# A change to a kernel

A Trainium2 kernel in raw Bass. Each change is traced through the code before it is run; then its result is given, and at the end why.

## The inputs

From the reference program:

~~~python
D_MODEL = 1024
BATCH = 1
SEQ = 256
DEPTH = 2
GRID_W = 64
CTX_LEN = 256
N_MIXERS = 2
N_ATTN_LAYERS = (DEPTH + 1) // 2
N_POOL_LAYERS = DEPTH // 2
N_MOD = 6
N_HEADS = 8
HEAD_DIM = 64
V_DIM = 2 * HEAD_DIM
ROPE_THETA = 10000.0
Q_BLOCK = 128
POOL_WINDOWS = (2, 4, 8, 16)
N_POOL_GROUPS = 4
POOL_GROUP_DIM = D_MODEL // N_POOL_GROUPS
N_EXPERTS = 32
N_EXPERT_GROUPS = 4
EXPERTS_PER_GROUP = N_EXPERTS // N_EXPERT_GROUPS
TOP_K = 2
D_EXPERT = D_MODEL // 2
MOE_BLOCK = 256
NORM_EPS = 1e-6
kernel_name = 'hybrid_diffattn_pool_moe_dit'
_drawn_inputs = setup_inputs
def setup_inputs(seed: int = 0) -> dict:
    key = jax.random.key(seed)
    ks = jax.random.split(key, 26)
    f32 = jnp.float32
    D = D_MODEL
    G = POOL_GROUP_DIM
    def nrm(k, shape, scale):
        return jax.random.normal(k, shape, f32) * scale
    return {
        'x': nrm(ks[0], (BATCH, SEQ, D), 1.0),
        'c': nrm(ks[1], (BATCH, D), 1.0),
        'ctx': nrm(ks[2], (BATCH, CTX_LEN, D), 1.0),
        'c_ctx': nrm(ks[3], (D,), 1.0),
        'ada_w': nrm(ks[4], (DEPTH, D, N_MOD * D), 0.5 * D ** -0.5),
        'ada_b': nrm(ks[5], (DEPTH, N_MOD * D), 0.01),
        'norm1_g': 1.0 + nrm(ks[6], (DEPTH, D), 0.05),
        'norm2_g': 1.0 + nrm(ks[7], (DEPTH, D), 0.05),
        'attn_w_in': nrm(ks[8], (N_ATTN_LAYERS, D, 3 * D), D ** -0.5),
        'attn_w_out': nrm(ks[9], (N_ATTN_LAYERS, N_HEADS * V_DIM, D), (N_HEADS * V_DIM) ** -0.5),
        'attn_q_gain': 1.0 + nrm(ks[10], (N_ATTN_LAYERS, HEAD_DIM), 0.05),
        'attn_k_gain': 1.0 + nrm(ks[11], (N_ATTN_LAYERS, HEAD_DIM), 0.05),
        'attn_lq1': nrm(ks[12], (N_ATTN_LAYERS, HEAD_DIM), 0.1),
        'attn_lk1': nrm(ks[13], (N_ATTN_LAYERS, HEAD_DIM), 0.1),
        'attn_lq2': nrm(ks[14], (N_ATTN_LAYERS, HEAD_DIM), 0.1),
        'attn_lk2': nrm(ks[15], (N_ATTN_LAYERS, HEAD_DIM), 0.1),
        'attn_sub_gain': 1.0 + nrm(ks[16], (N_ATTN_LAYERS, V_DIM), 0.05),
        'pool_w_in': nrm(ks[17], (N_POOL_LAYERS, D, D), D ** -0.5),
        'pool_w_group': nrm(ks[18], (N_POOL_LAYERS, N_POOL_GROUPS, G, G), G ** -0.5),
        'pool_scale': 1.0 + nrm(ks[19], (N_POOL_LAYERS, D), 0.1),
        'pool_w_out': nrm(ks[20], (N_POOL_LAYERS, D, D), D ** -0.5),
        'router_w': nrm(ks[21], (D, N_EXPERTS), D ** -0.5),
        'router_b': nrm(ks[22], (N_EXPERTS,), 0.01),
        'moe_w_gate': nrm(ks[23], (DEPTH, N_EXPERTS, D, D_EXPERT), D ** -0.5),
        'moe_w_up': nrm(ks[24], (DEPTH, N_EXPERTS, D, D_EXPERT), D ** -0.5),
        'moe_w_down': nrm(ks[25], (DEPTH, N_EXPERTS, D_EXPERT, D), D_EXPERT ** -0.5),
    }
def setup_inputs(seed=0):
    import zlib
    import numpy as np
    out = dict(_drawn_inputs(seed))
    spreads = {}
    factors = {'attn_q_gain': 5.665, 'attn_lq2': 8.0, 'router_b': 3.139}
    for name, (base, spread) in spreads.items():
        noise = np.random.default_rng([zlib.crc32(name.encode()), seed]).standard_normal(out[name].shape)
        drawn = base * np.exp(spread * noise) if base else spread * noise
        out[name] = jnp.asarray(drawn.astype(out[name].dtype))
    for name, factor in factors.items():
        out[name] = (out[name] * factor).astype(out[name].dtype)
    return out
~~~

## The kernel

This version passes the check below. Parts that the changes do not touch are left out, as marked.

~~~python
import math
from contextlib import ExitStack
import numpy as np
import concourse.bass as bass
from concourse import mybir
F32 = mybir.dt.float32
BF16 = mybir.dt.bfloat16
I32 = mybir.dt.int32
ALU = mybir.AluOpType
ACT = mybir.ActivationFunctionType
AX = mybir.AxisListType.X
P = 128
D = 1024
KC = D // P
SEQ = 256
NT = SEQ // P
HEADS, HD = 8, 64
EPS = 1e-6
LAM_INIT = 0.8 - 0.6 * math.exp(-0.3 * 0)
SCALE = HD ** -0.5
NE, NG, PER_G = 32, 4, 8
FF = 512
SLOTS = 64
OVER = (2 * SEQ) // (SLOTS + 1)
PAIR = 2 * SLOTS
BODY = 6
TURNS = NE // BODY
HALF = SEQ
WINDOWS = (2, 4, 8, 16)
PAD = max(WINDOWS) // 2
UP = SEQ + 2 * PAD
C_ID, C_TRI, C_ONES, C_SEL = 0, 128, 256, 384
C_IOTA = 512
C_STACK = C_IOTA + HALF
C_W4 = C_STACK + 32
C_W32 = C_W4 + 4
C_DELTA = C_W32 + 32
N_CONST = C_DELTA + 32
C_DIAG = N_CONST
N_CONST_D = C_DIAG + 16
V_C, V_N1, V_N2, V_PS, V_SUB, V_ADA = 0, 16, 32, 48, 56, 57
N_VEC = V_ADA + 64
R_QG, R_KG, R_LQ, R_RB = 0, 64, 128, 384
N_ROW = 416
OUT_SCALE = 1 - LAM_INIT
PE_BLOCKS = (0, 1, 8, 9, 10, 11)
ADA_AT = {0: 8, 2: 9, 6: 10, 8: 11}
UNIT_LOADS = ((0, 2, 9, 11), (1, 3, 8, 10), ("k", 4, 5, 6, 7))
COL_PARTS = (0, 1, 3, 4)
SPREAD_PARTS = (3, 4)
SPREAD_COLS = [V_N2, V_N2 + 8] + [V_ADA + 8 * (4 * l + q) for l in range(2) for q in (2, 3)]
def constants():
    c = np.zeros((P, N_CONST_D), np.float32)
    r = np.arange(P)
    c[:, C_ID:C_ID + P] = np.eye(P)
    c[:, C_TRI:C_TRI + P] = r[:, None] < r[None, :]
    c[:, C_ONES:C_ONES + P] = 1
# ... lines 58 to 75 left out
def program(nc, x_d, ctx_d, ada_w, ada_b, w_in, w_out, pool_in, pool_grp, pool_out, router_w,
            w_gate, w_up, w_down, vec_d, row_d, const_d, rope_d, inv_n_d, out_d):
    stack = ExitStack()
    with stack:
        def sb(name, n, dt=F32):
            return stack.enter_context(nc.sbuf_tensor(name, [P, n], dt))
        def sem(name):
            return stack.enter_context(nc.semaphore(name))
        ring = sb("ring", 36864)
        X = sb("X", 2048)
        KQH = sb("KQH", 10240)
        KT = KQH[:, 0:4096]
        QT = KQH[:, 4096:6144]
        HT = KQH[:, 6144:10240]
        TMP = sb("TMP", 2048)
# ... lines 91 to 93 left out
        ccols = sb("ccols", KC * 32)
# ... lines 95 to 98 left out
        PS = stack.enter_context(nc.psum_tensor("PS", [P, 8, 512], F32))
        def bank(i, n=1):
            return PS[:, i, :] if n == 1 else PS[:, i:i + n, :].rearrange("p b n -> p (b n)")
        ident = const[:, C_ID:C_ID + P]
        tri = const[:, C_TRI:C_TRI + P]
        ones = const[:, C_ONES:C_ONES + P]
        sel = const[:, C_SEL:C_SEL + P]
        x_sb = X[:, :].rearrange("p (t d) -> p t d", t=NT)
        def unit(i):
            return ring[:, 8192 * i:8192 * (i + 1)].rearrange("p (k n) -> p k n", k=8)
        vals = ring[:, 24576:28672].rearrange("p (t n) -> p t n", t=4)
        work = 28672
        modraw = ring[:, work:work + 1024]
        acc_of = {5: ring[:, work + 3072:work + 4096], 7: ring[:, work + 5120:work + 6144]}
        raw = ring[:, work + 1024:work + 2048]
        sq = ring[:, work + 2048:work + 3072]
        ra = ring[:, work + 3072:work + 4096]
        rb = ring[:, work + 4096:work + 5120]
        qn = ring[:, work + 5120:work + 6144]
        xn0 = ring[:, work + 5120:work + 7168].rearrange("p (t d) -> p t d", t=NT)
        rope_raw = ring[:, work + 7168:work + 7424].rearrange("p (a t d) -> p a t d", a=2, t=NT)
        rows = ring[:, work + 7424:work + 7424 + N_ROW]
        lam_t = ring[:, work + 7840:work + 7968]
# ... lines 122 to 128 left out
        o_sb = ring[:, work + 5120:work + 6144].rearrange("p (b n) -> p b n", b=8)
# ... lines 130 to 153 left out
        part = [rope_g[:, 256 * a:256 * a + 256].rearrange("p (t n) -> p t n", t=NT) for a in range(2)]
# ... lines 155 to 159 left out
        mhalf = sb("mhalf", 16)
        def rt(i, n=64):
            return TMP[:, 64 * i:64 * i + n]
        def t2(ap):
            return ap.rearrange("p (t e) -> p t e", t=NT)
# ... lines 165 to 178 left out
        def ust(b, i, n=1):
            return stat[:, 50 + 10 * b + i:50 + 10 * b + i + n]
        def inv_z(u, m, n=1):
            return stat[:, 2 * (u % 4) + m:2 * (u % 4) + m + n]
        oss, oms = stat[:, 18:34], stat[:, 34:50]
        def col(l, what):
            c = 32 * l + 8 * what
            return cols[:, c:c + 8]
        def bias_col(i):
            l, p = divmod(i, 6)
            c = V_ADA + 8 * (4 * l + COL_PARTS.index(p))
            return vec[:, c:c + 8]
        const_in, rows_in, vec_in, x_in, ctx_in = (sem(n) for n in ("const_in", "rows_in", "vec_in", "x_in", "ctx_in"))
        rw_in, bias0_in, bias1_in = sem("rw_in"), sem("bias0_in"), sem("bias1_in")
        unit_in = [[sem(f"unit_in_{u}_{half}") for half in range(2)] for u in range(3)]
        w_in_s = {n: sem(f"w{n}_in") for n in "vqo"}
        chain = sem("chain")
        zeroed, minus_half, silu_c, lam_sum, lam_exp = (sem(n) for n in ("zeroed", "minus_half", "silu_c", "lam_sum", "lam_exp"))
        ss_ready, ms_ready, pow_done, xn0_ready = (sem(n) for n in ("ss_ready", "ms_ready", "pow_done", "xn0_ready"))
        mod_mm, mod_raw, mod_fin, mod_used, ada_acc = (sem(n) for n in ("mod_mm", "mod_raw", "mod_fin", "mod_used", "ada_acc"))
        xt_x, xt_c, h_x, h_c = (sem(n) for n in ("xt_x", "xt_c", "h_x", "h_c"))
        proj_done, proj_used, sq_ready, qn_ready, kq_tr, kq_in = (sem(n) for n in ("proj_done", "proj_used", "sq_ready", "qn_ready", "kq_tr", "kq_in"))
        scored, max_ready, exp_done, w_ready, w_tr, wT_ready, pv_done, o_ready, on_ready, o_tr, oT_ready = (
            sem(n) for n in ("scored", "max_ready", "exp_done", "w_ready", "w_tr", "wT_ready", "pv_done", "o_ready", "on_ready", "o_tr", "oT_ready"))
        op_done, x_upd, ssn_ready, xn_ready, nt_tr, h2_v, h2_a = (sem(n) for n in ("op_done", "x_upd", "ssn_ready", "xn_ready", "nt_tr", "h2_v", "h2_a"))
        rt_part, rt_sb, rt_logit, lg_ready, lg_exp, rt_sel, rt_cnt, routed = (sem(n) for n in ("rt_part", "rt_sb", "rt_logit", "lg_ready", "lg_exp", "rt_sel", "rt_cnt", "routed"))
        pin_in, pout_in, invn_in, u_done, up_ready, d_ready, y1_done, y1_ready, po_done = (
            sem(n) for n in ("pin_in", "pout_in", "invn_in", "u_done", "up_ready", "d_ready", "y1_done", "y1_ready", "po_done"))
        diag_in, spread_in, spread_mm = sem("diag_in"), sem("spread_in"), sem("spread_mm")
        out_stored, borders = sem("out_stored"), sem("borders")
        class Layer:
            def __init__(self, l):
                self.l = l
                self.gu_in = [sem(f"gu_in{l}_{i}") for i in range(3)]
                self.gu2_in = [sem(f"gu2_in{l}_{i}") for i in range(3)]
                self.gu_half = sem(f"gu_half{l}")
                self.dn_in = [sem(f"dn_in{l}_{i}") for i in range(3)]
                (self.slots_known, self.picked, self.chosen, self.sg_ready, self.xg_done, self.xs_v, self.xs_a, self.xw_ready, self.gu_done,
                 self.silu_done, self.h_ready, self.tr_done, self.t_ready, self.dn_done, self.y_v, self.y_a, self.acc_done) = (
                    sem(f"{n}{l}") for n in ("slots_known", "picked", "chosen", "sg_ready", "xg_done", "xs_v", "xs_a", "xw_ready", "gu_done",
                                             "silu_done", "h_ready", "tr_done", "t_ready", "dn_done", "y_v", "y_a", "acc_done"))
                self.ov_in, self.ov_pe, self.ov_act, self.ov_dve, self.ov_xw = (sem(f"ov_{n}{l}") for n in ("in", "pe", "act", "dve", "xw"))
            def slot(self, e):
                return (e + self.l) % 3
        layers = [Layer(0), Layer(1)]
# ... lines 224 to 226 left out
        def _(sp):
            def rows_of(w, c0, n):
                return w.rearrange("(k p) n -> p k n", p=P)[:, :, c0:c0 + n]
            def load_expert(L, e, s, freed=False):
                for part in range(2):
                    if freed:
                        sp.wait_ge((L.gu_half, L.gu_done)[part], e - 2)
                    for a, w in enumerate((w_gate, w_up)):
                        sp.dma_start(gu_w[s][:, a, 4 * part:4 * part + 4, :],
                                     w[L.l, e].rearrange("(p k) f -> p k f", p=P)[:, 4 * part:4 * part + 4, :]
                                     ).then_inc((L.gu_in, L.gu2_in)[part][s], 16)
                if freed:
                    sp.wait_ge(L.dn_done, e - 2)
                sp.dma_start(dn_rows[s], w_down[L.l, e].rearrange("(a p b) n -> p a b n", a=2, b=2)).then_inc(L.dn_in[s], 16)
            sp.dma_start(vec[:, :], vec_d).then_inc(vec_in, 16)
            sp.dma_start(ctx_sb, ctx_d[0].rearrange("(t p) d -> p t d", p=P)).then_inc(ctx_in, 16)
            sp.dma_start(x_sb, x_d[0].rearrange("(t p) d -> p t d", p=P)).then_inc(x_in, 16)
            def load_ada(i, u):
                for half in range(2):
                    sp.dma_start(unit(u)[:, :, 512 * half:512 * half + 512],
                                 rows_of(ada_w[i // 6], D * (i % 6) + 512 * half, 512)).then_inc(unit_in[u][half], 16)
            def load_rows(i, part, u):
                w = ada_w[i // 6, 512 * part:512 * part + 512, D * (i % 6):D * (i % 6) + D]
                sp.dma_start(unit(u)[:, 4 * part:4 * part + 4, :], w.rearrange("(k p) n -> p k n", p=P)).then_inc(unit_in[u][part], 16)
            load_ada(0, 0)
            load_ada(1, 1)
            for half in range(2):
                sp.dma_start(unit(2)[:, :, 512 * half:512 * half + 512],
                             rows_of(w_in[0], D + 512 * half, 512)).then_inc(unit_in[2][half], 16)
            for i in range(2, 4):
                sp.wait_ge(mod_mm, 2 * i - 2)
                for part in range(2):
                    load_rows(i, part, i % 2)
            sp.wait_ge(ada_acc, 2)
            sp.dma_start(unit(0), rows_of(w_in[0], 2 * D, D)).then_inc(w_in_s["v"], 16)
            sp.wait_ge(ada_acc, 4)
            sp.dma_start(unit(1), rows_of(w_in[0], 0, D)).then_inc(w_in_s["q"], 16)
            for i in range(4, 8):
                for part in range(2):
                    if i == 4:
                        sp.wait_ge(proj_done, 4)
                    else:
                        sp.wait_ge(ada_acc, 2 * (i - 3) + part + 1)
                    load_rows(i, part, 2)
                if i == 5:
                    sp.wait_ge(proj_done, 6)
                    load_ada(8, 1)
            sp.wait_ge(ada_acc, 12)
            sp.dma_start(unit(2), rows_of(w_out[0], 0, D)).then_inc(w_in_s["o"], 16)
            sp.wait_ge(proj_done, 10)
            load_ada(9, 0)
            sp.wait_ge(mod_mm, 6)
            load_ada(10, 1)
            sp.wait_ge(mod_mm, 8)
            load_ada(11, 0)
            L = layers[0]
            sp.wait_ge(mod_mm, 12)
            load_expert(L, 0, 0)
            sp.wait_ge(oT_ready, 4)
            sp.wait_ge(mod_used, 12)
            load_expert(L, 2, 2)
            sp.wait_ge(op_done, 4)
            load_expert(L, 1, 1)
            for L in layers:
                with sp.Fori(0, (NE - 5) // 3) as it:
                    for c in range(3):
# ... lines 293 to 326 left out
        def _(pool):
            nc.gpsimd.memset(mhalf[:, :], -0.5).then_inc(minus_half, 1)
            pool.wait_ge(minus_half, 1)
            def inverse_root(n, ap):
                pool.wait_ge(ms_ready, n + 1)
                nc.gpsimd.tensor_tensor(ap, ap, mhalf[:, 0:ap.shape[1]], ALU.pow).then_inc(pow_done, 1)
            inverse_root(0, ms0[:, 0:2])
            inverse_root(1, ms0[:, 2:4])
            for n in range(6):
                inverse_root(2 + n, msk)
            for g in range(4):
                inverse_root(8 + g, oms[:, 4 * g:4 * g + 4])
            def windows(L):
                def window(e, b):
                    slot0 = pool.value_load(first_slot[0:1, e:e + 1] if isinstance(e, int) else first_slot[0:1, bass.ds(e, 1)],
                                            min_val=0, max_val=2 * SEQ)
                    return nc.gpsimd.tensor_copy(xw[b], KQH[:, bass.ds(slot0 + xd0, 4096)].rearrange("p (k n) -> p k n", k=KC)[:, :, 0:SLOTS])
                pool.wait_ge(L.slots_known, 1)
                pool.wait_ge(L.xs_v, 8)
                pool.wait_ge(L.xs_a, 8)
                for e in (1, 2):
                    window(e, e % 2).then_inc(L.xw_ready, 1)
                with pool.Fori(0, (NE - 3) // 2) as it:
                    for c in range(2):
                        pool.wait_ge(L.gu_done, 2 * it + (2 + c))
                        window(2 * it + (3 + c), (3 + c) % 2).then_inc(L.xw_ready, 1)
                pool.wait_ge(L.gu_done, NE - 2)
                window(NE - 1, (NE - 1) % 2).then_inc(L.xw_ready, 1)
                pool.wait_ge(routed, L.l + 1)
                n_ov = pool.value_load(ov_info[0:1, OVER:OVER + 1], min_val=0, max_val=OVER)
                with pool.If(n_ov > 0):
                    pool.wait_ge(L.gu_done, NE)
                    with pool.Fori(0, OVER) as i:
                        with pool.If(i < n_ov):
                            pool.wait_ge(L.dn_done, NE + i)
                            window(i + NE, 0).then_inc(L.ov_xw, 1)
            inverse_root(12, msn[:, 0:1])
# ... lines 364 to 369 left out
        def _(pe):
            mm, tr = nc.tensor.matmul, nc.tensor.transpose
            def ada_mm(i, u):
                if i == 0:
                    pe.wait_ge(silu_c, 1)
                else:
                    pe.wait_ge(mod_used, i)
                for half in range(2):
                    pe.wait_ge(unit_in[u][half], 16 * UNIT_LOADS[u].index(i) + 16)
                    for c in range(2):
                        for j in range(4):
                            k = 2 * j + c
                            ins = mm(PS[32 * j:32 * j + 32, half, :], ccols[:, 32 * k:32 * k + 32],
                                     unit(u)[:, k, 512 * half:512 * half + 512], start=c == 0, stop=c == 1)
                    ins.then_inc(mod_mm, 1)
            def by_column(i, v, k):
                if i % 6 in SPREAD_PARTS:
                    return v.rearrange("p (q k) -> p k q", k=KC)[:, k, :]
                return v[:, P * k:P * k + P]
            def ada_fin(i):
                if i in PE_BLOCKS:
                    n = PE_BLOCKS.index(i)
                    for half in range(2):
                        pe.wait_ge(mod_raw, 2 * n + (2 if i % 6 in SPREAD_PARTS else half + 1))
                        if i % 6 in COL_PARTS:
                            for k in range(4 * half, 4 * half + 4):
                                ins = tr(PS[:, half, 128 * (k % 4):128 * (k % 4) + 128], by_column(i, modraw, k), ident)
                        else:
                            ins = mm(bank(half), sel, modraw[:, 512 * half:512 * half + 512], start=True, stop=True)
                else:
                    pe.wait_ge(ada_acc, 2 * (i - 1))
                    pe.wait_ge(mod_used, i)
                    acc = acc_of.get(i, modraw)
                    if i % 6 in COL_PARTS:
                        for k in range(KC):
                            ins = mm(PS[:, 0, k:k + 1], by_column(i, acc, k), ones[:, 0:1], start=True, stop=True)
                    else:
                        for half in range(2):
                            ins = mm(bank(half), ones, acc[:, 512 * half:512 * half + 512], start=True, stop=True)
                ins.then_inc(mod_fin, 1)
            pe.wait_ge(const_in, 16)
            pe.wait_ge(spread_in, 1)
# ... lines 412 to 414 left out
            for k in range(KC):
                if k == 0:
                    pe.wait_ge(xn0_ready, 2)
                if k >= 2:
                    pe.wait_ge(h_x, k - 1)
                    pe.wait_ge(h_c, k - 1)
                for t in range(NT):
# ... lines 422 to 430 left out
            def proj(n):
# ... lines 432 to 436 left out
                for half in range(2):
                    if which == "k":
                        pe.wait_ge(unit_in[2][half], 16)
                    for k in range(KC):
                        if n == 0 and half == 0:
                            pe.wait_ge(h_x, KC + k + 1)
                        elif n == 2 and half == 0:
                            pe.wait_ge(h_c, KC + k + 1)
# ... lines 445 to 450 left out
            def kq_transpose(m):
                pe.wait_ge(qn_ready, m + 1)
                if m >= 1:
                    pe.wait_ge(kq_in, m)
                for h in range(HEADS):
                    ins = tr(PS[:, 2 + h // 4, P * (h % 4):P * (h % 4) + P], qn[:, P * h:P * h + P], ident)
                ins.then_inc(kq_tr, 1)
            def scores(u):
                qt, h = divmod(u, HEADS)
                if u >= 2:
                    pe.wait_ge(exp_done, u - 1)
                else:
                    pe.wait_ge(proj_used, 9 + u)
                for m in range(2):
                    half = slice(HD * m, HD * m + HD)
                    ins = mm(bank(4 + 2 * (u % 2) + m), qT[half, h, P * qt:P * qt + P], kT[half, h, :], start=True, stop=True)
                ins.then_inc(scored, 1)
            def turn_outputs(g):
                pe.wait_ge(on_ready, g + 1)
                if g >= 2:
                    pe.wait_ge(mod_used, 12)
                else:
                    pe.wait_ge(wT_ready, 4 * g + 7)
                for j in range(4):
                    ins = tr(PS[:, (2, 2, 0, 1)[g], P * j:P * j + P], o_sb[:, 4 * (g % 2) + j, :], ident)
                ins.then_inc(o_tr, 1)
            for n in range(10):
                if n == 9:
                    pe.wait_ge(kq_in, 6)
                    scores(0)
                proj(n)
                if 1 <= n <= 6:
                    kq_transpose(n - 1)
            scores(1)
            def values_product(u):
                pe.wait_ge(wT_ready, u + 1)
                if u >= 1:
                    pe.wait_ge(o_ready, 2 * u)
                h = u % HEADS
                for c in range(4):
                    ins = mm(PS[:, 3, 0:128], wT[:, u % 2, c, :], vals[:, c, P * h:P * h + P], start=c == 0, stop=c == 3)
                ins.then_inc(pv_done, 1)
            def project_outputs(q):
                for h in range(HEADS):
                    ins = mm(bank(4 + q), oT[:, h, P * (q // 2):P * (q // 2) + P],
                             unit(2)[:, h, 512 * (q % 2):512 * (q % 2) + 512], start=h == 0, stop=h == HEADS - 1)
                ins.then_inc(op_done, 1)
            for u in range(16):
                if u == 15:
                    pe.wait_ge(w_in_s["o"], 16)
                    pe.wait_ge(exp_done, 15)
                    pe.wait_ge(oT_ready, 2)
                    project_outputs(0)
                if u < 14:
                    scores(u + 2)
                pe.wait_ge(w_ready, u + 1)
                if u >= 1:
                    pe.wait_ge(wT_ready, u)
                if u in (7, 11):
                    pe.wait_ge(oT_ready, u // 4)
                for c in range(4):
                    ins = tr(PS[:, 2, P * c:P * c + P], wmix[:, u % 2, P * c:P * c + P], ident)
                ins.then_inc(w_tr, 1)
                if u >= 1:
                    values_product(u - 1)
                if u in (6, 10, 14):
                    turn_outputs((u - 6) // 4)
                if u in ADA_AT:
                    ada_mm(ADA_AT[u], (1, 0, 1, 0)[ADA_AT[u] - 8])
                if u - 1 in ADA_AT:
                    ada_fin(ADA_AT[u - 1])
            values_product(15)
            for q in range(1, 4):
                if q == 2:
                    pe.wait_ge(exp_done, 16)
                    pe.wait_ge(oT_ready, 4)
                project_outputs(q)
                if q == 1:
                    turn_outputs(3)
            def norm_transpose(n):
                pe.wait_ge(xn_ready, 2 * n + 2)
                for k in range(KC):
                    if k >= 4:
                        pe.wait_ge((h2_v, h2_a)[k % 2], 4 * n + (k - 4) // 2 + 1)
                    for t in range(NT):
                        ins = tr(PS[:, 4 + k % 4, P * t:P * t + P], xn[:, t, P * k:P * k + P], ident)
                    ins.then_inc(nt_tr, 1)
                pe.wait_ge(h2_v, 4 * n + 4)
                pe.wait_ge(h2_a, 4 * n + 4)
            def route_products(L):
# ... lines 541 to 557 left out
                mm(PS[:, 2, 64:96], ones, chosen[:, 1, :], start=False, stop=True).then_inc(rt_cnt, 1)
            def accumulate_zero(start, done=None):
                z = ccols[:, :].bitcast(BF16)
                for b in range(4):
                    ins = mm(bank(b), z[:, 0:128], z[:, :], start=start, stop=not start, skip_group_check=True)
                    if done:
                        ins.then_inc(done, 1)
            def gather(half, k):
                b = 4 + k % 4 if half == 0 else (7, 3)[k % 2]
                for t in range(NT):
                    ins = mm(PS[:, b, 0:HALF], xn[:, t, P * k:P * k + P], picked[:, t, :],
                             start=t == 0, stop=t == NT - 1)
                return ins
            def gate_up(s, xs, ks):
                for k in ks:
                    for f in range(2):
                        ins = mm(PS[64 * f:64 * f + 64, 4, :], xs[:, k, 0:SLOTS],
                                 gu_w[s][:, :, k, 256 * f:256 * f + 256], start=k == 0, stop=k == KC - 1)
                return ins
            def transposes(s2):
                if s2 is not None:
                    for t in range(NT):
                        tr(PS[:, 5, P * t:P * t + P], s2[:, t, :], ident)
                for c in range(2):
                    ins = tr(PS[:, 5, 256 + P * c:256 + P * c + P], h_sb[:, P * c:P * c + P], ident)
                return ins
            def down(s):
                for c in range(4):
                    a, b = divmod(c, 2)
                    lhs = t_sb[:, 256 + P * b + 64 * a:256 + P * b + 64 * a + 64]
                    for f in range(2):
                        ins = mm(PS[64 * f:64 * f + 64, 6, :], lhs, dn_w[s][:, c, 512 * f:512 * f + 512],
                                 start=c == 0, stop=c == 3)
                return ins
            def combine():
                for t in range(NT):
                    for f in range(2):
                        mm(bank(2 * t + f), t_sb[:, P * t:P * t + P], y_sb[:, 512 * f:512 * f + 512], start=False, stop=False,
                           skip_group_check=True)
# ... lines 597 to 616 left out
                def step(e, c, it, last=False):
                    n = c + 1
                    pe.wait_ge(L.h_ready, e + 1)
                    if c % 2 == 0:
                        pe.wait_ge(L.sg_ready, 3 * it + (c // 2 + 1))
                    transposes(None if c % 2 else sg).then_inc(L.tr_done, 1)
                    if not last:
                        pe.wait_ge(L.gu_in[L.slot(n)], (2 * it + n // 3) * 32 + 32)
                        pe.wait_ge(L.xw_ready, e + 1)
                        gate_up(L.slot(n), xw[n % 2], range(4)).then_inc(L.gu_half, 1)
                    pe.wait_ge(L.t_ready, e + 1)
                    pe.wait_ge(L.dn_in[L.slot(c)], (2 * it + c // 3) * 16 + 16)
                    if c % 2:
                        pe.wait_ge(L.y_v, e)
                        pe.wait_ge(L.y_a, e)
                    down(L.slot(c)).then_inc(L.dn_done, 1)
                    if not last:
                        pe.wait_ge(L.gu2_in[L.slot(n)], (2 * it + n // 3) * 32 + 32)
                        gate_up(L.slot(n), xw[n % 2], range(4, KC)).then_inc(L.gu_done, 1)
                    if c % 2:
                        pe.wait_ge(L.y_v, e + 1)
                        pe.wait_ge(L.y_a, e + 1)
                        combine()
# ... lines 640 to 694 left out
        def _(act):
            A = nc.scalar.activation
# ... lines 697 to 710 left out
            for t in range(NT):
                act.wait_ge(ss_ready, 2 + t)
                A(sq, x_sb[:, t, :], ACT.Square, accum_out=ss0[:, 2 + t:3 + t]).then_inc(ss_ready, 1)
            def mod_copy(i):
                n = PE_BLOCKS.index(i)
                if i >= 1:
                    act.wait_ge(mod_fin, i)
                for half in range(2):
                    act.wait_ge(mod_mm, 2 * n + half + 1)
                    nc.scalar.copy(modraw[:, 512 * half:512 * half + 512], bank(half)).then_inc(mod_raw, 1)
            for k in range(KC):
                act.wait_ge(xt_c, k + 1)
                nc.scalar.copy(hT[:, k, 256:512], PS[:, 6 + k % 2, 0:256]).then_inc(h_c, 1)
            mod_copy(0)
            mod_copy(1)
            act.wait_ge(mod_used, 2)
            act.wait_ge(h_c, KC)
            for k in range(KC):
# ... lines 729 to 734 left out
            def kq_copy(m):
                act.wait_ge(kq_tr, m + 1)
                src = bank(2, 2).rearrange("p (h t) -> p h t", h=HEADS)
                if m < 4:
                    ins = nc.scalar.copy(kT[:, :, P * m:P * m + P], src)
                else:
                    ins = nc.scalar.copy(qT[:, :, P * (m - 4):P * (m - 4) + P], src)
                ins.then_inc(kq_in, 1)
            def exponentials(u):
                b = u % 2
                act.wait_ge(max_ready, u + 1)
                if u >= 2:
                    act.wait_ge(w_ready, u - 1)
                for m in range(2):
                    ins = A(probs[:, b, m, :], bank(4 + 2 * b + m), ACT.Exp, bias=ust(b, 2 + m),
                            scale=SCALE, accum_out=ust(b, 4 + m))
                ins.then_inc(exp_done, 1)
            def outputs(g):
                act.wait_ge(o_tr, g + 1)
                A(oT[:, 4 * (g % 2):4 * (g % 2) + 4, P * (g // 2):P * (g // 2) + P],
                  bank((2, 2, 0, 1)[g]).rearrange("p (j n) -> p j n", j=4), ACT.Identity,
                  scale=vec[:, V_SUB:V_SUB + 1]).then_inc(oT_ready, 1)
            for n in range(10):
                if n == 9:
                    exponentials(0)
                act.wait_ge(proj_done, n + 1)
                src = bank(4 + 2 * (n % 2), 2)
                if n >= 6:
                    nc.scalar.copy(vals[:, n - 6, :], src).then_inc(proj_used, 1)
                else:
# ... lines 765 to 774 left out
            def output_copy(u):
                act.wait_ge(pv_done, u + 1)
                if u >= 8 and u % 4 == 0:
                    act.wait_ge(o_tr, u // 4 - 1)
                A(o_sb[:, u % 8, :], PS[:, 3, 0:128], ACT.Identity, scale=inv_z(u, 0)).then_inc(o_ready, 1)
                if u >= 1:
                    act.wait_ge(o_ready, 2 * u)
                A(PS[:, 3, 128:256], PS[:, 3, 0:128], ACT.Square, scale=inv_z(u, 0),
                  accum_out=oss[:, u:u + 1]).then_inc(o_ready, 1)
            for u in range(16):
                act.wait_ge(w_tr, u + 1)
                if u >= 2:
                    act.wait_ge(pv_done, u - 1)
                nc.scalar.copy(wT[:, u % 2].rearrange("p c n -> p (c n)"), bank(2)).then_inc(wT_ready, 1)
                if u - 1 in ADA_AT:
                    mod_copy(ADA_AT[u - 1])
                if u < 14:
                    exponentials(u + 2)
                if u >= 1:
                    output_copy(u - 1)
                if u in (6, 10, 14):
                    outputs((u - 6) // 4)
            output_copy(15)
            outputs(3)
            def load_router():
                act.dma_start(rw, router_w.rearrange("(p k) e -> p k e", p=P)).then_inc(rw_in, 16)
            act.wait_ge(scored, 16)
            load_router()
            act.wait_ge(oT_ready, 4)
            act.wait_ge(mod_used, 12)
            def norm_part(n, l, what):
                for t in range(NT):
                    act.wait_ge(x_upd, 4 * n + 2 * t + 2)
                    if n or t:
                        act.wait_ge(ssn_ready, 2 * n + t)
                    A(bank(0, 2), x_sb[:, t, :], ACT.Square, accum_out=ssn[:, t:t + 1]).then_inc(ssn_ready, 1)
                for k in range(1, KC, 2):
                    act.wait_ge(nt_tr, 8 * n + k + 1)
                    A(h2T[:, k, :], PS[:, 4 + k % 4, 0:256], ACT.Identity, bias=col(l, what + 1)[:, k:k + 1],
                      scale=col(l, what)[:, k:k + 1]).then_inc(h2_a, 1)
            def route_part(L):
                act.wait_ge(rt_part, L.l + 1)
                nc.scalar.copy(part_lg, PS[:, 0, 0:256]).then_inc(rt_sb, 1)
                act.wait_ge(lg_ready, L.l + 1)
                A(rt(0), rt(0), ACT.Exp).then_inc(lg_exp, 1)
            def spread(L, half, k):
                b = 4 + k % 4 if half == 0 else (7, 3)[k % 2]
                act.wait_ge(L.xg_done, 8 * half + k + 1)
                A(dense[:, k, HALF * half:HALF * half + HALF], PS[:, b, 0:HALF], ACT.Identity,
                  bias=col(L.l, 3)[:, k:k + 1], scale=col(L.l, 2)[:, k:k + 1]).then_inc(L.xs_a, 1)
            def upper_outputs(second):
                return nc.scalar.copy(y_sb[64 * second:64 * second + 64, 512:1024], PS[64:128, 6, :])
            def experts(L):
# ... lines 828 to 831 left out
                for k in range(1, KC, 2):
                    spread(L, 1, k)
                def step(e, c, last=False):
                    act.wait_ge(L.tr_done, e + 1)
                    a = 256 * (c % 2)
                    nc.scalar.copy(t_sb[:, a:512], PS[:, 5, a:512]).then_inc(L.t_ready, 1)
                    act.wait_ge(L.dn_done, e + 1)
                    upper_outputs(c % 2).then_inc(L.y_a, 1)
                    if not last:
                        act.wait_ge(L.gu_done, e + 2)
                        act.wait_ge(L.h_ready, e + 1)
                        A(silu_sb, PS[:, 4, 0:256], ACT.Silu).then_inc(L.silu_done, 1)
# ... lines 844 to 850 left out
                with act.If(n_ov > 0):
                    with act.Fori(0, OVER) as i:
                        with act.If(i < n_ov):
                            act.wait_ge(L.ov_pe, 2 * i + 1)
                            A(silu_sb, PS[:, 4, 0:256], ACT.Silu).then_inc(L.ov_act, 1)
                            act.wait_ge(L.ov_pe, 2 * i + 2)
                            nc.scalar.copy(t_sb, bank(5)).then_inc(L.ov_act, 1)
                            act.wait_ge(L.dn_done, NE + i + 1)
                            upper_outputs(0).then_inc(L.ov_act, 1)
            norm_part(0, 0, 2)
            route_part(layers[0])
            experts(layers[0])
            act.wait_ge(layers[0].acc_done, 4)
            load_router()
            norm_part(1, 1, 0)
# ... lines 866 to 884 left out
        def _(dve):
            V = nc.vector
            linked = [0]
            def link(ins):
                linked[0] += 1
                ins.then_inc(chain, 1)
                dve.wait_ge(chain, linked[0])
# ... lines 892 to 920 left out
            def mod_use(i):
                l, p = divmod(i, 6)
                dve.wait_ge(mod_fin, i + 1)
                if i:
                    dve.wait_ge(mod_used, i)
                if p not in COL_PARTS:
                    dve.wait_ge((bias0_in, bias1_in)[l], 32)
                    g = gate_row[2 * l + (p == 5)]
                    V.tensor_tensor(g, bank(0, 2), g, ALU.add).then_inc(mod_used, 1)
                    return
                parts = bank(0, 2).rearrange("p (k j m) -> p k j m", k=KC, j=4)
                who = 2 if i < 2 else 1
                if i in PE_BLOCKS:
                    for m in range(who):
                        ins = V.reduce_sum(nt_tmp[:, 8 * m:8 * m + 8], parts[:, :, :, m], AX)
                    link(ins)
                q = COL_PARTS.index(p)
                for m in range(who):
                    to = col(2 if m else l, (1, 0, 3, 2)[q])
                    s = nt_tmp[:, 8 * m:8 * m + 8] if i in PE_BLOCKS else PS[:, 0, 0:8]
                    if q % 2 == 0:
                        ins = V.tensor_tensor(to, s, bias_col(i), ALU.add)
                    else:
                        ins = V.tensor_tensor(nt_tmp[:, 16 + 8 * m:24 + 8 * m], s, bias_col(i), ALU.add)
                if q % 2:
                    link(ins)
                    v0 = (V_N1 if q == 1 else V_N2) + 8 * l
                    for m in range(who):
                        to = col(2 if m else l, (1, 0, 3, 2)[q])
                        ins = V.scalar_tensor_tensor(to, nt_tmp[:, 16 + 8 * m:24 + 8 * m], 1.0, vec[:, v0:v0 + 8], ALU.add, ALU.mult)
                ins.then_inc(mod_used, 1)
# ... lines 952 to 1036 left out
            def maxima(u):
                b = u % 2
                dve.wait_ge(scored, u + 1)
                if u >= 2:
                    dve.wait_ge(w_ready, u - 1)
                link(V.reduce_max(ust(b, 0, 2), PS[:, 4 + 2 * b:6 + 2 * b, :], AX))
                V.tensor_scalar(ust(b, 2, 2), ust(b, 0, 2), -SCALE, None, ALU.mult).then_inc(max_ready, 1)
            def mix(u):
                b = u % 2
                dve.wait_ge(exp_done, u + 1)
                if u >= 4:
                    dve.wait_ge(o_ready, 2 * (u - 3))
                link(V.reciprocal(inv_z(u, 0, 2), ust(b, 4, 2)))
                link(V.tensor_scalar(ust(b, 8), inv_z(u, 1), ust(b, 4), neglam, ALU.mult, ALU.mult))
                if u >= 2:
                    dve.wait_ge(w_tr, u - 1)
                V.scalar_tensor_tensor(wmix[:, b, :], probs[:, b, 1, :], ust(b, 8), probs[:, b, 0, :],
                                       ALU.mult, ALU.add).then_inc(w_ready, 1)
            def squares(g):
                dve.wait_ge(o_ready, 8 * (g + 1))
                V.tensor_scalar(oms[:, 4 * g:4 * g + 4], oss[:, 4 * g:4 * g + 4], OUT_SCALE ** -2 / P, EPS * OUT_SCALE ** -2,
                                ALU.mult, ALU.add).then_inc(ms_ready, 1)
            def normalise(g):
                dve.wait_ge(pow_done, 8 + g + 1)
                o = o_sb[:, 4 * (g % 2):4 * (g % 2) + 4, :]
                V.tensor_tensor(o, o, oms[:, 4 * g:4 * g + 4].unsqueeze(2).broadcast_to([P, 4, P]), ALU.mult).then_inc(on_ready, 1)
            maxima(0)
            mix(0)
            mod_use(7)
            maxima(1)
            for u in range(16):
                if u in (5, 9, 13):
                    squares(u // 4 - 1)
                if u < 14:
                    maxima(u + 2)
                if u < 15:
                    mix(u + 1)
                if u in (5, 9, 13):
                    normalise(u // 4 - 1)
                if u - 1 in ADA_AT:
                    mod_use(ADA_AT[u - 1])
            squares(3)
            normalise(3)
            def residual(g, first, wait):
                for q in range(4):
                    wait(q)
                    if g or q:
                        dve.wait_ge(x_upd, 4 * g + q)
                    half = slice(512 * (q % 2), 512 * (q % 2) + 512)
                    link(V.tensor_tensor(res_t, bank(first + q), gate_row[g][:, half], ALU.mult))
                    xs = x_sb[:, q // 2, half]
                    V.tensor_tensor(xs, xs, res_t, ALU.add).then_inc(x_upd, 1)
            def norm_part(n, l, what):
# ... lines 1090 to 1104 left out
            def across(ap, n=NE):
                return ap.unsqueeze(2).broadcast_to([P, NT, n])
            def row(c, n, m=NT):
                return const[:, c:c + n].unsqueeze(1).broadcast_to([P, m, n])
# ... lines 1109 to 1138 left out
                def g8(ap, tt):
                    return ap[:, tt].unsqueeze(2).broadcast_to([P, NG, PER_G])
                def e4(ap, tt):
                    return ap[:, tt].rearrange("p (g s) -> p g s", g=NG)
# ... lines 1143 to 1148 left out
                def first_largest(v, oh):
                    link(V.reduce_max(v, pm, AX))
                    link(V.tensor_tensor(t, pm, across(v), ALU.is_equal))
                    link(V.tensor_tensor(t, t, row(C_W32, NE), ALU.mult))
                    link(V.reduce_max(tm, t, AX))
                    link(V.tensor_tensor(oh, t, across(tm), ALU.is_equal))
# ... lines 1155 to 1173 left out
            def pick(at):
                for t in range(NT):
                    ins = V.tensor_scalar(part_d[:, t, :], const[:, C_IOTA:C_IOTA + HALF], at[:, t:t + 1], None, ALU.is_equal)
                link(ins)
                for t in range(NT):
                    ins = V.scalar_tensor_tensor(picked[:, t, :], const[:, C_IOTA:C_IOTA + HALF], at[:, 2 + t:3 + t], part_d[:, t, :],
                                                 ALU.is_equal, ALU.add)
                return ins
# ... lines 1182 to 1208 left out
                def tiles(c):
                    return const[:, c:c + OVER].unsqueeze(2).broadcast_to(wide)
# ... lines 1211 to 1223 left out
            def choose(n, g, done, count, ready):
                for a in range(2):
                    for t in range(NT):
                        i = 2 * a + t
                        ins = V.tensor_scalar(part[a][:, t, 0:n], const[:, C_IOTA:C_IOTA + n], pcur[:, i:i + 1],
                                              gate[:, i:i + 1], ALU.is_equal, ALU.mult)
                ins.then_inc(done, 1)
                dve.wait_ge(done, count)
                V.tensor_tensor(g, part[0][:, :, 0:n], part[1][:, :, 0:n], ALU.add).then_inc(ready, 1)
            def spread_v(L, half, k):
                b = 4 + k % 4 if half == 0 else (7, 3)[k % 2]
                dve.wait_ge(L.xg_done, 8 * half + k + 1)
                V.tensor_scalar(dense[:, k, HALF * half:HALF * half + HALF], PS[:, b, 0:HALF],
                                col(L.l, 2)[:, k:k + 1], col(L.l, 3)[:, k:k + 1], ALU.mult, ALU.add).then_inc(L.xs_v, 1)
            def lower_outputs(second):
                return V.tensor_copy(y_sb[64 * second:64 * second + 64, 0:512], PS[0:64, 6, :])
# ... lines 1240 to 1248 left out
                def hidden(n):
                    dve.wait_ge(L.silu_done, n)
                    V.tensor_tensor(h_pairs, silu_sb.rearrange("p (q b) -> p q b", b=2),
                                    PS[:, 4, 256:512].rearrange("p (q b) -> p q b", b=2), ALU.mult).then_inc(L.h_ready, 1)
# ... lines 1253 to 1256 left out
                def step(e, c, it, last=False):
                    if c % 2 == 0 and not isinstance(it, int):
                        V.tensor_scalar(pcur, pcur, -float(PAIR), None, ALU.add).then_inc(L.chosen, 1)
                        g = 3 * it + c // 2
                        dve.wait_ge(L.chosen, 2 * g + 2)
                        dve.wait_ge(L.tr_done, e + 1)
                        choose(PAIR, sg, L.chosen, 2 * g + 3, L.sg_ready)
                    dve.wait_ge(L.dn_done, e + 1)
                    lower_outputs(c % 2).then_inc(L.y_v, 1)
                    if not last:
                        hidden(e + 2)
# ... lines 1268 to 1312 left out
_DIRECT = ["x", "ctx", "ada_w", "ada_b", "attn_w_in", "attn_w_out", "pool_w_in", "pool_w_group", "pool_w_out",
           "router_w", "moe_w_gate", "moe_w_up", "moe_w_down"]
def kernel(**inputs):
# ... lines 1316 to 1318 left out
    def columns(v):
        return v.reshape(-1, KC, P).transpose(2, 0, 1).reshape(P, -1)
# ... lines 1321 to 1329 left out
    args = [nc.dram_tensor(f"in_{n}", v.shape, mybir.dt.from_np(v.dtype), kind="ExternalInput").ap() for n, v in arrays.items()]
    out = nc.dram_tensor("out", (1, SEQ, D), F32, kind="ExternalOutput").ap()
# ... lines 1332 to 1335 left out
~~~

## The check

Each version is built for the chip and then run in the instruction-level simulator with its race detector on. The run must end, and the outputs must be finite and agree with the reference within bounds. A version can fail by a data race, a semaphore race, a deadlock, NaN or inf, wrong values, a read of memory that it has not written, or a refusal by the build. The simulator fills memory that was never written with NaN and refuses most reads of bytes that still belong to an earlier tile.

## Change 1, to the kernel above

~~~diff
--- before.py
+++ after.py
@@ -43,9 +43,10 @@
 R_QG, R_KG, R_LQ, R_RB = 0, 64, 128, 384
 N_ROW = 416
 OUT_SCALE = 1 - LAM_INIT
-PE_BLOCKS = (0, 1, 8, 9, 10, 11)
-ADA_AT = {0: 8, 2: 9, 6: 10, 8: 11}
-UNIT_LOADS = ((0, 2, 9, 11), (1, 3, 8, 10), ("k", 4, 5, 6, 7))
+PE_BLOCKS = (0, 1)
+LATE_BLOCKS = (8, 9, 10, 11)
+ADA_AT = {2: 8, 4: 9, 9: 10}
+UNIT_LOADS = ((0, 2), (1, 3, 8, 9, 10, 11), ("k", 4, 5, 6, 7))
 COL_PARTS = (0, 1, 3, 4)
 SPREAD_PARTS = (3, 4)
 SPREAD_COLS = [V_N2, V_N2 + 8] + [V_ADA + 8 * (4 * l + q) for l in range(2) for q in (2, 3)]
@@ -109,7 +110,8 @@
         vals = ring[:, 24576:28672].rearrange("p (t n) -> p t n", t=4)
         work = 28672
         modraw = ring[:, work:work + 1024]
-        acc_of = {5: ring[:, work + 3072:work + 4096], 7: ring[:, work + 5120:work + 6144]}
+        late_acc = ring[:, work + 6144:work + 7168]
+        acc_of = {5: ring[:, work + 3072:work + 4096], 7: ring[:, work + 5120:work + 6144]} | {i: late_acc for i in LATE_BLOCKS}
         raw = ring[:, work + 1024:work + 2048]
         sq = ring[:, work + 2048:work + 3072]
         ra = ring[:, work + 3072:work + 4096]
@@ -196,6 +198,9 @@
         zeroed, minus_half, silu_c, lam_sum, lam_exp = (sem(n) for n in ("zeroed", "minus_half", "silu_c", "lam_sum", "lam_exp"))
         ss_ready, ms_ready, pow_done, xn0_ready = (sem(n) for n in ("ss_ready", "ms_ready", "pow_done", "xn0_ready"))
         mod_mm, mod_raw, mod_fin, mod_used, ada_acc = (sem(n) for n in ("mod_mm", "mod_raw", "mod_fin", "mod_used", "ada_acc"))
+        late_step = sem("late_step")
+        def late_steps(i, part):
+            return 7 * LATE_BLOCKS.index(i) + (3, 7)[part]
         xt_x, xt_c, h_x, h_c = (sem(n) for n in ("xt_x", "xt_c", "h_x", "h_c"))
         proj_done, proj_used, sq_ready, qn_ready, kq_tr, kq_in = (sem(n) for n in ("proj_done", "proj_used", "sq_ready", "qn_ready", "kq_tr", "kq_in"))
         scored, max_ready, exp_done, w_ready, w_tr, wT_ready, pv_done, o_ready, on_ready, o_tr, oT_ready = (
@@ -270,17 +275,22 @@
                     load_rows(i, part, 2)
                 if i == 5:
                     sp.wait_ge(proj_done, 6)
-                    load_ada(8, 1)
+                    for part in range(2):
+                        load_rows(8, part, 1)
+                if i == 6:
+                    sp.wait_ge(late_step, late_steps(8, 0))
+                    load_rows(9, 0, 1)
             sp.wait_ge(ada_acc, 12)
             sp.dma_start(unit(2), rows_of(w_out[0], 0, D)).then_inc(w_in_s["o"], 16)
+            for i in range(9, 12):
+                for part in range(2):
+                    if (i, part) == (9, 0):
+                        continue
+                    sp.wait_ge(late_step, late_steps(i - 1, part))
+                    load_rows(i, part, 1)
+            L = layers[0]
             sp.wait_ge(proj_done, 10)
-            load_ada(9, 0)
-            sp.wait_ge(mod_mm, 6)
-            load_ada(10, 1)
-            sp.wait_ge(mod_mm, 8)
-            load_ada(11, 0)
-            L = layers[0]
-            sp.wait_ge(mod_mm, 12)
+            sp.wait_ge(late_step, late_steps(11, 0))
             load_expert(L, 0, 0)
             sp.wait_ge(oT_ready, 4)
             sp.wait_ge(mod_used, 12)
@@ -334,8 +344,35 @@
             inverse_root(1, ms0[:, 2:4])
             for n in range(6):
                 inverse_root(2 + n, msk)
-            for g in range(4):
-                inverse_root(8 + g, oms[:, 4 * g:4 * g + 4])
+            steps = [0]
+            def step(ins):
+                steps[0] += 1
+                ins.then_inc(late_step, 1)
+                pool.wait_ge(late_step, steps[0])
+            def late_accumulate(i, part):
+                w = [unit(1)[:, 4 * part + k, :] for k in range(4)]
+                pool.wait_ge(unit_in[1][part], 16 * UNIT_LOADS[1].index(i) + 16)
+                for k in range(4):
+                    c = 32 * (4 * part + k)
+                    ins = nc.gpsimd.tensor_scalar(w[k], w[k], ccols[:, c:c + 1], None, ALU.mult)
+                step(ins)
+                nc.gpsimd.tensor_tensor(w[0], w[0], w[1], ALU.add)
+                step(nc.gpsimd.tensor_tensor(w[2], w[2], w[3], ALU.add))
+                if part == 0:
+                    if i > LATE_BLOCKS[0]:
+                        pool.wait_ge(mod_fin, i)
+                    step(nc.gpsimd.tensor_tensor(late_acc, w[0], w[2], ALU.add))
+                else:
+                    step(nc.gpsimd.tensor_tensor(w[0], w[0], w[2], ALU.add))
+                    step(nc.gpsimd.tensor_tensor(late_acc, late_acc, w[0], ALU.add))
+            pool.wait_ge(h_x, KC)
+            g = 0
+            for i in LATE_BLOCKS:
+                for part in range(2):
+                    late_accumulate(i, part)
+                    if i >= 10:
+                        inverse_root(8 + g, oms[:, 4 * g:4 * g + 4])
+                        g += 1
             def windows(L):
                 def window(e, b):
                     slot0 = pool.value_load(first_slot[0:1, e:e + 1] if isinstance(e, int) else first_slot[0:1, bass.ds(e, 1)],
@@ -397,7 +434,10 @@
                         else:
                             ins = mm(bank(half), sel, modraw[:, 512 * half:512 * half + 512], start=True, stop=True)
                 else:
-                    pe.wait_ge(ada_acc, 2 * (i - 1))
+                    if i in LATE_BLOCKS:
+                        pe.wait_ge(late_step, late_steps(i, 1))
+                    else:
+                        pe.wait_ge(ada_acc, 2 * (i - 1))
                     pe.wait_ge(mod_used, i)
                     acc = acc_of.get(i, modraw)
                     if i % 6 in COL_PARTS:
@@ -467,12 +507,9 @@
                 ins.then_inc(scored, 1)
             def turn_outputs(g):
                 pe.wait_ge(on_ready, g + 1)
-                if g >= 2:
-                    pe.wait_ge(mod_used, 12)
-                else:
-                    pe.wait_ge(wT_ready, 4 * g + 7)
+                pe.wait_ge(wT_ready, min(4 * g + 7, 16))
                 for j in range(4):
-                    ins = tr(PS[:, (2, 2, 0, 1)[g], P * j:P * j + P], o_sb[:, 4 * (g % 2) + j, :], ident)
+                    ins = tr(PS[:, 2, P * j:P * j + P], o_sb[:, 4 * (g % 2) + j, :], ident)
                 ins.then_inc(o_tr, 1)
             for n in range(10):
                 if n == 9:
@@ -506,7 +543,7 @@
                 pe.wait_ge(w_ready, u + 1)
                 if u >= 1:
                     pe.wait_ge(wT_ready, u)
-                if u in (7, 11):
+                if u in (7, 11, 15):
                     pe.wait_ge(oT_ready, u // 4)
                 for c in range(4):
                     ins = tr(PS[:, 2, P * c:P * c + P], wmix[:, u % 2, P * c:P * c + P], ident)
@@ -516,9 +553,7 @@
                 if u in (6, 10, 14):
                     turn_outputs((u - 6) // 4)
                 if u in ADA_AT:
-                    ada_mm(ADA_AT[u], (1, 0, 1, 0)[ADA_AT[u] - 8])
-                if u - 1 in ADA_AT:
-                    ada_fin(ADA_AT[u - 1])
+                    ada_fin(ADA_AT[u])
             values_product(15)
             for q in range(1, 4):
                 if q == 2:
@@ -527,6 +562,7 @@
                 project_outputs(q)
                 if q == 1:
                     turn_outputs(3)
+                    ada_fin(11)
             def norm_transpose(n):
                 pe.wait_ge(xn_ready, 2 * n + 2)
                 for k in range(KC):
@@ -752,7 +788,7 @@
             def outputs(g):
                 act.wait_ge(o_tr, g + 1)
                 A(oT[:, 4 * (g % 2):4 * (g % 2) + 4, P * (g // 2):P * (g // 2) + P],
-                  bank((2, 2, 0, 1)[g]).rearrange("p (j n) -> p j n", j=4), ACT.Identity,
+                  bank(2).rearrange("p (j n) -> p j n", j=4), ACT.Identity,
                   scale=vec[:, V_SUB:V_SUB + 1]).then_inc(oT_ready, 1)
             for n in range(10):
                 if n == 9:
@@ -786,8 +822,6 @@
                 if u >= 2:
                     act.wait_ge(pv_done, u - 1)
                 nc.scalar.copy(wT[:, u % 2].rearrange("p c n -> p (c n)"), bank(2)).then_inc(wT_ready, 1)
-                if u - 1 in ADA_AT:
-                    mod_copy(ADA_AT[u - 1])
                 if u < 14:
                     exponentials(u + 2)
                 if u >= 1:
@@ -1073,10 +1107,11 @@
                     mix(u + 1)
                 if u in (5, 9, 13):
                     normalise(u // 4 - 1)
-                if u - 1 in ADA_AT:
-                    mod_use(ADA_AT[u - 1])
+                if u in ADA_AT:
+                    mod_use(ADA_AT[u])
             squares(3)
             normalise(3)
+            mod_use(11)
             def residual(g, first, wait):
                 for q in range(4):
                     wait(q)
~~~

### Trace

1. Hunks in order.
 - Constants: `PE_BLOCKS` becomes (0, 1), with a new `LATE_BLOCKS`, `ADA_AT` and `UNIT_LOADS`.
 - `late_acc` at work+6144..7168 serves blocks 8 to 11.
 - `late_step` semaphore and `late_steps(i, part)`.
 - SP: row loads of 8..11 into unit(1), and a new gate before `load_expert(L, 0, 0)`.
 - Pool: `late_accumulate`, with the four `oms` roots interleaved.
 - PE: the `ada_fin` wait; `turn_outputs` always in bank 2; the wait at u=15; `ada_fin` at u=2, 4, 9 and after `turn_outputs(3)`.
 - ACT: `outputs` reads bank 2; late `mod_copy` calls removed.
 - DVE: `mod_use` at u=2, 4, 9 and after `normalise(3)`.

2. Do the counts of `late_step` match? Part 0 makes three `step` calls (multiply, add, add) and part 1 makes four, so seven per block. The helper gives 3 and 7 for block 8, 10 and 14 for 9, 17 and 21 for 10, 24 and 28 for 11. Pool is the only incrementer, and it waits after each increment. The names `steps` and `step` are local to the Pool function.

3. Do the unit(1) counts match? `load_ada(1, 1)` gives 16 on each half and `load_rows(3, part, 1)` gives 32. The q weights use `w_in_s["q"]`. Block 8 has index 2, hence 48; block 11 has index 5, hence 96. Each part is reloaded only after the previous block's steps on that part, so no two loads of one semaphore are in flight together. Load (9,0) waits for 3, when w[0] and w[2] of part 0 have been read; (11,1) waits for 21. Block 8 overwrites the q weights after `proj_done` 6, the same point as the old `load_ada(8, 1)`.

4. Is Pool's in-place arithmetic ordered? Four multiplies run on distinct slices and only the last carries the increment. Each Q7 core takes its shares in order, and the Trainium skill says an instruction completes only when all eight cores are done, so the fourth's completion covers the first three. The same holds for the two adds into w[0] and w[2]. All reads stay in the same partitions, and waits separate each dependent pair. Operands are fp32 SBUF, with `ccols[:, c:c + 1]` as a [P,1] scalar, so nothing touches PSUM.

5. Is the sum the right one? Rows "(k p) n" go to unit row 4*part+k, and the scalar is column 32*(4*part+k), the m=0 column that `ada_mm` used for c. `ones` then sums over partitions. Blocks 9 and 10 (p 3, 4) go through `by_column` into PS[:, 0, 0:8], which `mod_use` reads since they left `PE_BLOCKS`. Blocks 8 and 11 fill banks 0 and 1 with the full row, as the `gate_row` branch reads. The arithmetic agrees.

6. Who else owns `late_acc`? `xn0` covers work+5120..7168; `h_x` >= 8 means its eight transposed copies were taken, and the first write is later still, behind block 8's load at `proj_done` 6. `o_sb`, `qn` and acc 7 end at 6144; `rope_raw` starts at 7168. The definitions around `o_sb` are left out, so another alias cannot be excluded from the print. Reuse between blocks: part 0 waits `mod_fin` >= i, which is `ada_fin(i-1)` finished reading (9 for block 9).

7. Does a cycle arise through the roots, now behind accumulations? Root 8 follows (10,0), which needs `mod_fin` 10 from PE at u=4. That needs `late_step` 14 and `mod_used` 9, the latter from DVE at u=2. DVE first needs root 8 in `normalise(0)` at u=5. Root 9 follows (10,1), needing load after 14, and `squares(1)` at u=9; step 21, which `ada_fin(10)` at PE u=9 wants, comes before that root. Root 10 follows (11,0), needing `mod_fin` 11 from PE u=9; DVE wants it at u=13. Root 11 follows (11,1); step 28 precedes it. No edge runs backwards here.

8. Can SP block itself at i == 6? It waits for step 3, hence for roots 2 to 7, before loading block 7. A cycle would need DVE to accumulate block 7 before the last kq item. That placement is partly left out (accumulate, kq_item). What is printed: load 6 already waits for `ada_acc` 7 and 8 and comes after `proj_done` 6, so block 7's data is due well past projection 5. Nothing printed makes the cycle. After the loop, (9,1) waits `ada_acc` 12, reached before `mod_use(7)` and so before the head loop's needs.

9. Bank 2 in `turn_outputs(2)`: at u=14 it follows the `wmix` transposes, and waits `wT_ready` 15, the ACT copy of that bank. ACT then runs `output_copy(13)` (pv_done 14, already issued on PE) and `outputs(2)`, raising `oT_ready` to 3. PE at u=15 waits 15//4 = 3 before rewriting bank 2. For g=3 the wait is min(19, 16) = 16, the last wT copy, and ACT runs `outputs(3)` last. Middle trip g=1 keeps 11. Ordering holds for both reader and writer.

10. Banks 0 and 1: the removed `mod_used` 12 wait in `turn_outputs` guarded these banks, which it no longer uses. `ada_fin(i)` waits `mod_used` i: 8 from `mod_use(7)`, 9 from u=2, 10 from u=4, 11 from u=9. At the end, `ada_fin(11)` follows `turn_outputs(3)`, which needs `on_ready` 4 from `normalise(3)`; `mod_use(11)` then completes. ACT waits `mod_used` 12 before `norm_part` writes bank(0, 2). The printed `mod_mm` waits left are 2 and 4 on SP and at most 4 in `mod_copy`, and four increments remain.

11. Expert loads. One slot takes 8192 + 4096 = 12288 words and three fill the 36864-word ring; if slot 0 is words 0..12288, it overlaps unit(0) and exactly part 0 of unit(1) (8192..12288). Step 24 is the last read of part 0, and part 1 writes from 12288 up. `proj_done` 10 frees unit(0). Slot 2, which holds `late_acc`, waits `mod_used` 12; slot 1 comes later on the same queue, after `op_done` 4.

12. `ccols` later serves as zeros in `accumulate_zero`; the zeroing line is left out. Pool's last read precedes `late_step` 28, `mod_fin` 12 and `mod_used` 12, so a zeroing after that point is ordered.

13. No printed line yields a fault. The riskiest access is the load of expert 0 over part 0 of unit(1), closed by `sp.wait_ge(late_step, late_steps(11, 0))`. Residual doubt lies in the unseen aliases of work+6144, the zeroing of `ccols`, and the DVE order behind SP's wait at i == 6. The forecast is a pass.

Verdict before the run: it passes the check (chance of passing: 84 in 100).

### Result

The version passed the check. It also gave the right result on a Trainium2 chip.

## Why change 1 passed

A near version deadlocked:

~~~text
DeadlockException: Deadlock detected!
simulate(): machine quiescent with 26 timeline(s) still parked — deadlock:
  core 0 I-1300: parked on SemWait { wait: SyncWait { sync_type: semaphore, id: 131, ant_name: Some("ada_acc"), wait_mode: sem_ge_imm, wait_value: Some(12), wait_reg: None }, receive_overhead_ns: 12 }
  core 0 I-2969: parked on SemWait { wait: SyncWait { sync_type: semaphore, id: 145, ant_name: Some("max_ready"), wait_mode: sem_ge_imm, wait_value: Some(1), wait_reg: None }, receive_overhead_ns: 8 }
[cut]
~~~

From that version to this one (the hunks that bear on the fault; 4 others are left out):

~~~diff
--- before.py
+++ after.py
@@ -277,5 +279,5 @@
                         load_rows(8, part, 1)
                 if i == 6:
-                    sp.wait_ge(late_half, 1)
+                    sp.wait_ge(late_step, late_steps(8, 0))
                     load_rows(9, 0, 1)
             sp.wait_ge(ada_acc, 12)
@@ -359,16 +360,18 @@
                 step(nc.gpsimd.tensor_tensor(w[2], w[2], w[3], ALU.add))
                 if part == 0:
-                    pool.wait_ge(mod_fin, i)
+                    if i > LATE_BLOCKS[0]:
+                        pool.wait_ge(mod_fin, i)
                     step(nc.gpsimd.tensor_tensor(late_acc, w[0], w[2], ALU.add))
                 else:
                     step(nc.gpsimd.tensor_tensor(w[0], w[0], w[2], ALU.add))
                     step(nc.gpsimd.tensor_tensor(late_acc, late_acc, w[0], ALU.add))
-                nc.gpsimd.tensor_copy(mhalf[0:1, 15:16], mhalf[0:1, 14:15]).then_inc(late_half, 1)
             pool.wait_ge(h_x, KC)
+            g = 0
             for i in LATE_BLOCKS:
                 for part in range(2):
                     late_accumulate(i, part)
-            for g in range(4):
-                inverse_root(8 + g, oms[:, 4 * g:4 * g + 4])
+                    if i >= 10:
+                        inverse_root(8 + g, oms[:, 4 * g:4 * g + 4])
+                        g += 1
             def windows(L):
                 def window(e, b):
~~~

The place most easily broken is Pool's first late block. At `if i == 6` SP stops on `late_steps(8, 0)` = 3 after both parts of block 6 are loaded and before it loads block 7's rows. The third increment comes after the `mod_fin` wait in part 0, so that wait must not apply to block 8. The line that keeps it right is `if i > LATE_BLOCKS[0]:`.

The near version waited `mod_fin` 8 there. Only `ada_fin(7)` raises it to 8, and that needs `ada_acc` 12, hence block 7, which SP loads after `late_half` 1, which Pool raises after the `mod_fin` wait. The ring is closed. The message's `ada_acc` wait of 12 fits `pe.wait_ge(ada_acc, 2 * (i - 1))` with i = 7 (likely PE, since SP also has a 12 but would stop earlier). ACT's `max_ready` 1 is likely a downstream victim.

The same diff moves the roots. All four after block 11 would close a second ring (not run on its own): Pool's (11, 0) needs `mod_fin` 11 from PE at u=9, while PE at u=6 needs `on_ready` 1, hence root 8. Now root 8 follows (10, 0), which needs only `mod_fin` 10 from u=4.

The rule comes from the code: no wait may depend on a load that is gated by an increment which comes later on the waiting engine.

The trace in hindsight. The forecast was right. Step 7 closed the second ring by recounted values: root 8 after (10,0), `mod_fin` 10 at u=4, DVE's need at u=5. Step 8 asked the deciding question about i == 6 but did not name `if i > LATE_BLOCKS[0]:`, the line that keeps Pool's third step free of block 7; it closed on load order and "Nothing printed makes the cycle". 

Steps 6, 8, 11 and 12 rested partly on left-out lines: aliases of work+6144, DVE's accumulation order, the expert slot layout, the zeroing of `ccols`. The pass and the chip run show no fault from these in this version.

To carry over. When accumulation moves to another engine and its step count gates a later load, follow the first block's wait back through every producer to that same load, and test separately whether work queued behind it on that engine is needed earlier by others.
